# Two-layer transformer trunk with delta-rule scan, attention and squared-ReLU MLP

A Trainium2 kernel in Tile, and a series of changes to it. Each change is traced through the code, then its result is given.

The kernel runs its layers over 1024 rows in eight tiles of 128, with every loop unrolled when the kernel is built. `split` divides a matmul operand into a high and a low part, and `mm3` adds three products of those parts in a PSUM bank. After the output projection, `finish_rows` normalises each row tile and `to_forms` builds the block sums for a seven-product scheme, parking tiles 0 to 3 in the two halves of `raw`. `up_unit5` then runs sixteen units with scratch in the four parts of `X`, and each unit's `last` is deferred by `unit_tail` into the next unit, or past the loop for unit 15. Tracked dependencies and tile slots order the engines, and `To` additionally chains the matmuls of the MLP in code order.

## The inputs

The reference program's inputs, by name, type and shape:

~~~text
x: float32 [1, 1024, 1024]
w_in: float32 [2, 1024, 4896]
conv_w: float32 [2, 5, 1536]
a_log: float32 [2, 2, 8]
dt_bias: float32 [2, 2, 8]
dn_norm_w: float32 [2, 64]
attn_sink: float32 [2, 8]
w_up_a: float32 [2, 512, 1024]
w_up_b: float32 [2, 512, 1024]
w_out: float32 [2, 1024, 1024]
norm_mix_pre: float32 [2, 1024]
norm_mix_post: float32 [2, 1024]
norm_mlp_pre: float32 [2, 1024]
norm_mlp_post: float32 [2, 1024]
w_mlp_in: float32 [2, 1024, 4096]
w_mlp_out: float32 [2, 4096, 1024]
~~~

## The kernel

This version passes the check below. Parts that the changes do not touch are left out, as marked.

~~~python
import numpy as np
from contextlib import ExitStack
import concourse.bass as bass
import concourse.tile as tile
from concourse import mybir
from concourse._compat import with_exitstack
F32 = mybir.dt.float32
F32R = mybir.dt.float32r
BF16 = mybir.dt.bfloat16
AF = mybir.ActivationFunctionType
ALU = mybir.AluOpType
AX = mybir.AxisListType.X
PSUM = bass.MemoryType.PSUM
P = 128
S = 1024
D = 1024
NT = S // P
DEPTH = 2
NH = 8
NPAIR = 4
DFF = 4096
EPS = 1e-6
NEG = -1.0e4
MASKED = -1.0e30
LA_SLOTS = (4, 4, 2, 2)
LOAD_AT = (0, 2, 4)
PREP_AT = (0, 1, 3, 5)
ZIP_AT = ((1, 2, 5, 6), (2, 5, 8, 9), (7, 8, 11, 12), (7, 11, 13, 14))
ATT_EACH = 8
FILL = ((1, 4), 0, 1, 1, 2, 1, 1)
# ... lines 31 to 34 left out
DVE_LO = ("zA00", "zB00", "ub0", "ub1", "ub2", "ub3", "ua0", "ua1", "ua2", "ua3")
C4_BUFS = 5
SC_BUFS = 9
EARLY = 3
TURN_AT = (1, 3, 5, 7)
C_DQ, C_DK, C_DV, C_DZ, C_GT, C_AQ, C_AK, C_AV, C_GA, C_GB = (
# ... lines 41 to 68 left out
def trunk(ctx, tc, x, w_in, conv_w, a_log, dt_bias, dn_norm_w, attn_sink, w_up_a, w_up_b, w_out,
# ... lines 70 to 72 left out
    V, A, G, T, SY = nc.vector, nc.scalar, nc.gpsimd, nc.tensor, nc.sync
    pool = lambda name, bufs=1, **k: tc.tile_pool(name=name, bufs=bufs, reuse_waits="tile", **k)
    cst = ctx.enter_context(tc.tile_pool(name="cst", bufs=1))
    actp = ctx.enter_context(tc.tile_pool(name="actp", bufs=1, side="right"))
    psm = ctx.enter_context(tc.tile_pool(name="psm", bufs=2, space=PSUM))
    psx = ctx.enter_context(tc.tile_pool(name="psx", bufs=2, space=PSUM))
    ax_n = [0]
    def block(i, shape, dt, name):
        return actp.tile(shape, dt, tag=f"act{i}", name=name)
    def act_tile(i, name):
        return block(i, [P, 2, 8, 512], F32R, name)
    def act_form(i, name):
        return block(i, [P, 2, 2, 4, 512], F32R, name)
    mm_n, mm_tags = [0], ["m", "m", "d"]
    def ps_mm(name, tag=None):
        if tag is None:
            tag = mm_tags[mm_n[0] % len(mm_tags)]
            mm_n[0] += 1
        return psm.tile([P, 512], F32, tag=tag, bufs=1 if tag == "d" else 2, name=name)
    def ps_ax(name, tag=None):
        if tag is None:
            tag = ("a", "b", "a", "b", "c")[ax_n[0] % 5]
            ax_n[0] += 1
        return psx.tile([P, 512], F32, tag=tag, bufs=1 if tag == "c" else 2, name=name)
    ident = cst.tile([P, P], F32, name="ident")
    SY.dma_start(ident, c_ident)
    mhalf = cst.tile([P, 16], F32, name="mhalf")
    V.memset(mhalf, -0.5)
    cw = cst.tile([P, 12, 2 * 5], F32, name="cw")
    nsink = cst.tile([P, 2, NH], F32, name="nsink")
    dnw = cst.tile([P, 2, 64], F32, name="dnw")
    dtb = cst.tile([P, 2, 16], F32, name="dtb")
    rate = cst.tile([P, 2, 16], F32, name="rate")
    def params(SY):
        SY.dma_start(nsink, attn_sink.partition_broadcast(P))
        SY.dma_start(dnw, dn_norm_w.partition_broadcast(P))
        SY.dma_start(dtb, dt_bias.rearrange("l d h -> l (d h)").partition_broadcast(P))
        SY.dma_start(rate, a_log.rearrange("l d h -> l (d h)").partition_broadcast(P))
        V.tensor_scalar(nsink, nsink, -1.0, None, ALU.mult)
        V.tensor_scalar(dnw, dnw, 0.5, None, ALU.mult)
        A.activation(rate, rate, AF.Exp)
    class InOrder:
        def __init__(self, eng):
            self.eng, self.last = eng, None
        def __getattr__(self, op):
            def issue(*a, **k):
                ins = getattr(self.eng, op)(*a, **k)
                if self.last is not None:
                    tc.add_manual_dep(ins.ins, self.last.ins.name, mybir.DependencyInfo(
                        mybir.DependencyClass.NoSync, mybir.DependencyReason.DATA), reason="in order")
                self.last = ins
                return ins
            return issue
    def split(dst_hi, dst_lo, src, scale=None):
        if scale is None:
            A.copy(dst_hi, src)
            V.tensor_tensor(dst_lo, src, dst_hi, ALU.subtract)
        else:
            A.activation(dst_hi, src, AF.Copy, scale=scale)
            V.scalar_tensor_tensor(dst_lo, src, scale, dst_hi, ALU.mult, ALU.subtract)
    wu_n = [0]
    def weight_unit(wp, own, src, kk, n, name):
# ... lines 135 to 138 left out
        st = ps_.tile([P, 1024], F32, tag="st", bufs=bs, name="st_" + name)
        SY.dma_start(st[:, :kk * n].rearrange("p (k n) -> p k n", n=n), src)
        w = pw.tile([P, 2, 1024], F32R, tag="whl", bufs=bw, name="w_" + name)
# ... lines 142 to 145 left out
        return hi, lo
    def mm3(o, lh, ll, rh, rl, first, last, eng=T, joins=False):
        eng.matmul(o, lhsT=lh, rhs=rh, start=first, stop=False, skip_group_check=joins)
        eng.matmul(o, lhsT=lh, rhs=rl, start=False, stop=False, skip_group_check=joins)
        eng.matmul(o, lhsT=ll, rhs=rh, start=False, stop=last, skip_group_check=joins)
    def rstd_of(pl, ss, n, inv, tagp, engines=(V, G)):
        ms = pl.tile([P, n], F32, tag=tagp + "ms", bufs=2, name=tagp + "ms")
        engines[0].tensor_scalar(ms, ss, inv, EPS, ALU.mult, ALU.add)
        r = pl.tile([P, n], F32, tag=tagp + "rs", bufs=2, name=tagp + "rs")
        engines[1].tensor_tensor(r, ms, mhalf[:, :n], ALU.pow)
        return r
    def norm_to_T(*a):
        normed_rows(*a)(T)
    def normed_rows(pl, xt, wrow, halves, t, xn, jk, bank=None):
        ss = pl.tile([P, 1], F32, tag="nss", bufs=2, name="nss")
# ... lines 161 to 166 left out
        def turned(eng):
            for q in range(2):
                ps = ps_ax("ps_nT", bank)
                for k in range(4):
                    eng.transpose(ps[:, k * P:(k + 1) * P], xn[:, q, k * P:(k + 1) * P], ident)
                pv = ps.rearrange("p (k n) -> p k n", n=P)
                split(dst[:, 0, 4 * q:4 * q + 4, c0:c0 + P], dst[:, 1, 4 * q:4 * q + 4, c0:c0 + P], pv)
        return turned
    def wrow_tile(pl, src, name):
        w = pl.tile([P, D], F32, tag="wrow", bufs=2, name=name)
        SY.dma_start(w, src.partition_broadcast(P))
        return w
    class Units:
# ... lines 180 to 202 left out
        def want(self, name, loads, width):
            self.index[name] = len(self.specs)
            self.specs.append((loads, width, name))
        def trace(self, eng=SY):
            loads, width, name = self.specs[len(self.live)]
            st = wmain.tile([P, 1024], F32, tag="st", bufs=2, name="st_" + name)
# ... lines 209 to 212 left out
            w = pw.tile([P, 2, 1024], F32R, tag="whl", bufs=bw, name="w_" + name)
# ... lines 214 to 219 left out
        def ahead(self, n):
            while len(self.live) < min(len(self.specs), n):
                self.trace()
        def unit(self, name):
            self.ahead(self.index[name] + 3)
            return self.live[self.index[name]]
# ... lines 226 to 229 left out
    for l in range(depth):
# ... lines 231 to 234 left out
        GR = [dr([2, NT, NH, P], f"GR{k}") for k in range(2)]
# ... lines 236 to 247 left out
        with ExitStack() as whole:
            unit, convs, queries, gates = units.unit, units.convs, units.queries, units.gates
            def win_unit(name):
                w = unit(name)
                return w[:, 0].rearrange("p (k n) -> p k n", n=P), w[:, 1].rearrange("p (k n) -> p k n", n=P)
            def formA(hi, lo, hf, name):
                ps = ps_mm(name)
                for k in range(8):
                    mm3(ps, hi[:, k, :], lo[:, k, :], hT[hf][:, 0, k, :], hT[hf][:, 1, k, :], k == 0, k == 7)
                return ps
            with pool(f"P1_{l}") as p1, ExitStack() as outer, ExitStack() as inner:
                pa = inner.enter_context(pool(f"PA_{l}"))
                Vs = pa.tile([P, NT, 2, 2, 64], F32R, name="Vs")
                dec = p1.tile([P, 2, NPAIR, NT], F32, name="dec")
                gsb = p1.tile([P, NT, 32], F32, name="gsb")
                Ct = p1.tile([P, 2, 2, NPAIR, NT, 2], F32, name="Ct")
                KDt = p1.tile([P, 2, NPAIR, NT, 2], F32, name="KDt")
# ... lines 265 to 284 left out
                wz = pa.tile([P, 512], F32, tag="sc2", bufs=1, name="wz")
                def z_out(ps, n, c0, t):
                    if (t, c0) == (0, 0):
                        V.tensor_copy(wz.rearrange("p (h c) -> p h c", c=64),
                                      dnw[:, l].unsqueeze(1).to_broadcast([P, NH, 64]))
                    zt = pa.tile([P, 512], F32, tag="c4", bufs=C4_BUFS, name="zt")
                    A.activation(zt[:, :n], ps[:, :n], AF.Tanh, scale=0.5)
                    V.scalar_tensor_tensor(zt[:, :n], zt[:, :n], 1.0, ps[:, :n], ALU.add, ALU.mult)
                    V.tensor_tensor(zt[:, :n], zt[:, :n], wz[:, c0:c0 + n], ALU.mult)
                    SY.dma_start(Zd[t * P:(t + 1) * P, c0:c0 + n], zt[:, :n])
                Tz = InOrder(T)
                zs_done = [0]
                def turn_at(n):
                    if l > 0 and n in TURN_AT:
                        turns.pop(0)(Tz)
                normed = [0 if l == 0 else NT]
                def need_tile(t):
                    while normed[0] <= min(t, NT - 1):
                        u = normed[0]
                        normed[0] += 1
                        xn = pa.tile([P, D], F32, tag="c4", bufs=C4_BUFS, name="xn")
                        norm_to_T(pa, xs[:, u], w0, hT, u, xn.rearrange("p (q n) -> p q n", q=2), xn)
                if l == 0:
                    w0 = pa.tile([P, S + 4], F32, tag="pad", bufs=2, name="w0")[:, 0:D]
                    xs = block(2, [P, NT, D], F32, "xs")
                    for o in ORDER0:
                        if o == "w":
                            SYo.dma_start(w0, norm_mix_pre[0].partition_broadcast(P))
                        elif o == "z":
                            units.trace(SYo)
                        elif o == "p":
                            params(SYo)
                        else:
                            SYo.dma_start(xs[:, int(o)], x[0, int(o) * P:(int(o) + 1) * P, :])
                zs = ExitStack()
                units.zpool = zs.enter_context(pool(f"PZ_{l}"))
                units.ahead(5)
                def among(i):
                    return tc.high_priority(tc.cur_priority - marks[i]) if l > 0 and i < len(marks) else ExitStack()
                for hf in range(2):
                    zA = formB("zA", hf)
# ... lines 326 to 329 left out
                    for t, ps in formB("zB", hf):
                        z_out(ps, 176, 336, t)
                        A.copy(gsb[:, t, :], ps[:, 176:208])
                        pv = ps[:, 208:336].rearrange("p (a d) -> p a d", d=64)
                        split(Vs[:, t, :, 0, :], Vs[:, t, :, 1, :], pv)
                zs.close()
                ctr = block(2, [P, 8192], F32R, f"ctr_{l}")
                Qk = ctr[:, 0:4096].rearrange("p (g s) -> p g s", g=4)
                Kk = [ctr[:, 4096 + 2048 * kv:6144 + 2048 * kv].rearrange("p (a s) -> p a s", a=2) for kv in range(2)]
                def key_unit():
                    hi, lo = win_unit("ak")
                    for hf in range(2):
                        ps = formA(hi, lo, hf, "ps_ak")
                        cs = slice(512 * hf, 512 * hf + 512)
                        for kv in range(2):
                            sl, so = slice(64 * kv, 64 * kv + 64), slice(64 - 64 * kv, 128 - 64 * kv)
                            kh, kl = Kk[kv][:, 0, cs], Kk[kv][:, 1, cs]
                            A.copy(kh[sl], ps[sl])
                            A.copy(kh[so], ps[sl])
                            V.tensor_tensor(kl[sl], ps[sl], kh[sl], ALU.subtract)
                            V.tensor_tensor(kl[so], ps[sl], kh[sl], ALU.subtract)
                def query_unit(a):
                    hi, lo = win_unit(f"aq{a}")
                    for hf in range(2):
                        ps = formA(hi, lo, hf, "ps_aq")
                        for e in range(2):
                            g = 2 * (a % 2) + e
                            sl, so = slice(64 * e, 64 * e + 64), slice(64 - 64 * e, 128 - 64 * e)
                            qs = Qk[:, g, 512 * hf:512 * hf + 512]
                            inv_slope = 2.0 ** (2 * a + e + 1)
                            A.activation(qs[sl], ps[sl], AF.Copy, scale=inv_slope)
                            V.scalar_tensor_tensor(qs[so], ps[sl], inv_slope, qs[sl], ALU.mult, ALU.subtract)
                        yield
                key_unit()
                if l == 0:
                    pc = ps_ax("ps_cw")
                    for o, n in ((0, 8), (8, 4)):
                        cwr = pa.tile([10, 1024], F32, tag="c4", bufs=C4_BUFS, name="cwr")
# ... lines 368 to 371 left out
                tri_a = pa.tile([P, 8, P], F32, tag="c4", bufs=C4_BUFS, name="tri_a")
                SY.dma_start(tri_a, c_tri[:, 0:8])
                dsc = pa.tile([P, 1024], F32, tag="c4", bufs=C4_BUFS, name="dsc")
                SY.dma_start(dsc[:, 0:256].rearrange("p (m j) -> p m j", j=P), c_tri[:, 8:10])
                dsd = pa.tile([P, 1024], F32, tag="c4", bufs=C4_BUFS, name="dsd")
# ... lines 377 to 417 left out
                A.activation(KDt, KDt, AF.Exp)
                pd = ps_ax("ps_dec")
                for m in (2, 8):
                    T.matmul(pd[:, 0:P], lhsT=tri[m], rhs=dsd[:, 0:P], start=(m == 2), stop=(m == 8))
# ... lines 422 to 425 left out
                def gate_unit(g, c, halves=(0, 1)):
                    hi, lo = win_unit(f"g{g}{c}")
                    for hf in halves:
                        ps = formA(hi, lo, hf, "ps_gt")
                        tg_ = p1.tile([P, 512], F32, tag="ev", bufs=2, name="tg")
                        A.activation(tg_, ps, AF.Tanh, scale=0.5)
                        SY.dma_start(TGd[g][c][:, 512 * hf:512 * hf + 512], tg_)
                        yield
                def conv_tile(c, name):
                    hi, lo = win_unit(name)
                    pad = pa.tile([P, S + 4], F32, tag="pad", bufs=2, name="pad")
                    G.memset(pad[:, 0:2], 0.0)
                    G.memset(pad[:, S + 2:S + 4], 0.0)
                    for hf in range(2):
                        ps = formA(hi, lo, hf, "ps_cv")
                        A.copy(pad[:, 2 + 512 * hf:2 + 512 * (hf + 1)], ps)
                    cv = pa.tile([P, S], F32, tag="c4", bufs=C4_BUFS, name="cv")
                    wv = cw[:, c, 5 * l:5 * l + 5]
                    A.activation(cv, pad[:, 0:S], AF.Copy, scale=wv[:, 0:1])
                    for j in range(1, 5):
                        V.scalar_tensor_tensor(cv, pad[:, j:j + S], wv[:, j:j + 1], cv, ALU.mult, ALU.add)
                    th = pa.tile([P, S], F32, tag="c4", bufs=C4_BUFS, name="th")
                    A.activation(th, cv, AF.Tanh)
                    V.scalar_tensor_tensor(th, th, 1.0, cv, ALU.add, ALU.mult)
                    return th
                pb = inner.enter_context(pool(f"PB_{l}"))
                biasf = pb.tile([P, 3 * P], F32, tag="sc", bufs=SC_BUFS, name="biasf")
                SY.dma_start(biasf, c_bias)
                biasb = pb.tile([P, 3 * P], BF16, name="biasb")
                V.tensor_copy(biasb, biasf)
                def attn_scores(kv, qb):
# ... lines 457 to 461 left out
                    st = pb.tile([P, 4, 4], F32, tag="ast", bufs=3, name="ast")
# ... lines 463 to 465 left out
                    for g in range(4):
# ... lines 467 to 469 left out
                        sc = pb.tile([P, 3 * P], F32, tag="sc", bufs=SC_BUFS, name="sc")
# ... lines 471 to 487 left out
                def attn_out(kv, qb, scs):
# ... lines 489 to 492 left out
                    for e in range(2):
                        PT = pb.tile([P, 2, 3, 2, P], F32R, tag="PT", bufs=2, name="PT")
# ... lines 495 to 505 left out
                    ot = pb.tile([64, 2, 2, P], F32, tag="ot", bufs=1, name="ot")
                    A.copy(ot, pv[64:128].rearrange("p (a e i) -> p a e i", a=2, e=2))
                    os_ = pb.tile([P, 2, P], F32, tag="os", bufs=2, name="os")
# ... lines 509 to 513 left out
                def attention(kv):
                    prev = None
                    for qb in range(NT):
                        scs = None
                        for r_ in attn_scores(kv, qb):
                            scs = r_
                            yield
                        if prev is not None:
                            yield from attn_out(*prev)
                        prev = (kv, qb, scs)
                    yield from attn_out(*prev)
                def conv_unit(nm):
                    j, p = "qkv".index(nm[1]), int(nm[2])
                    th = conv_tile(4 * j + p, nm)
                    tm = pa.tile([P, NT, P], F32, tag="c4", bufs=C4_BUFS, name="tm")
                    for q in range(2):
# ... lines 530 to 536 left out
                        sq = pb.tile([P, 512], F32, tag="sq", bufs=1, name="sq")
                        A.activation(sq, ps, AF.Square)
                        ss = pb.tile([P, 8], F32, tag="l2s", bufs=2, name="l2s")
# ... lines 540 to 545 left out
                    SY.dma_start((TMd[j][p] if j < 2 else Vvd[p]).rearrange("t p c -> p t c"), tm)
                def dense(units):
                    for nm, _ in units:
                        if nm[0] == "a":
                            yield from query_unit(int(nm[2]))
                        else:
                            conv_unit(nm)
                            yield
# ... lines 554 to 561 left out
                KQall = pk.tile([P, NPAIR, NT, 2, P], F32, tag="kq", name="KQ")
# ... lines 563 to 566 left out
                def pair_load(p):
                    for j in (1, 0):
                        tms[p, j] = p1b.tile([P, NT, P], F32, tag="tm", bufs=2, name="tm")
                        SY.dma_start(tms[p, j], TMd[j][p].rearrange("t p c -> p t c"))
# ... lines 571 to 576 left out
                Lraw, Xs, O32, Psb = (p1b.tile([P, 32, 32], F32, name=n) for n in ("Lraw", "Xs", "O32", "Psb"))
                tmpx = p1b.tile([P, 256], F32, name="tmpx")
                def pair_prep(p):
                    KQ = KQs[p]
# ... lines 581 to 586 left out
                    for tg in range(4):
                        ts_ = slice(2 * tg, 2 * tg + 2)
                        es = []
                        for d in range(2):
                            g2 = p1b.tile([P, 4, P], F32, tag="gcb", bufs=4, name="g2")
# ... lines 592 to 620 left out
                def gather(q, d):
                    Lx = Lxs[d]
                    for b in range(4):
                        src = LKd[d][2 * q:2 * q + 2, :, :, 32 * b:32 * b + 32, 32 * b:32 * b + 32]
                        SY.dma_start((Lx, Lraw)[d][32 * b:32 * b + 32], src.rearrange("r t h j i -> (r t h) j i"))
                    if d == 1:
                        A.copy(Lx, Lraw.rearrange("p j i -> p i j"))
                def inverse(q, d):
                    Lx, Xi = Lxs[d], Xis[d]
                    A.activation(Xi, (Lx.rearrange("p j i -> p i j"), Lraw)[d], AF.Copy, scale=-1.0)
                    G.memset(Xi.rearrange("p i c -> p (i c)")[:, 0:1024:33], 1.0)
                    for k in range(1, 31):
                        n, m = 31 - k, k
                        tv = tmpx[:, :n * m].rearrange("p (i c) -> p i c", c=m)
                        V.tensor_tensor(tv, Lx[:, k, k + 1:32].unsqueeze(2).to_broadcast([P, n, m]),
                                        Xi[:, k, 0:m].unsqueeze(1).to_broadcast([P, n, m]), ALU.mult)
                        V.tensor_tensor(Xi[:, k + 1:32, 0:m], Xi[:, k + 1:32, 0:m], tv, ALU.subtract)
# ... lines 638 to 683 left out
                for hf in range(2):
                    for kv in range(2):
                        ob = p1b.tile([P, 4, 2, P], F32, tag="tm", bufs=2, name="ob")
# ... lines 687 to 695 left out
                def blocks(step):
                    b = slots[step % 2][:, 0:6144].rearrange("p (d x) -> p d x", d=2)
                    part = lambda o, n, c: b[:, :, o:o + n].rearrange("p d (r c) -> p d r c", c=c)
                    return part(0, 512, P), part(512, 512, P), part(1024, 512, P), part(1536, 512, 64), part(2048, 1024, P)
                def load(what, step):
# ... lines 701 to 703 left out
                    for d in range(2):
# ... lines 705 to 720 left out
                        else:
                            if step in (1, 2):
                                eg = p2.tile([P, NPAIR, P], F32, tag="t2", bufs=T2_BUFS, name="eg")
                            else:
                                eg = p1.tile([P, NPAIR, P], F32, tag="ev", bufs=2, name="eg")
# ... lines 726 to 731 left out
                def gate_load():
                    c = len(tbs)
                    if c == 0:
                        tbs.append([p1.tile([P, 512], F32, tag="ev", bufs=2, name="tb0") for hf in range(2)])
                        for hf in range(2):
                            SYo.dma_start(tbs[0][hf], TGd[1][0][:, 512 * hf:512 * hf + 512])
                    elif c < 8:
                        tb = p2.tile([P, S], F32, tag="tb", bufs=2, name="tb")
                        SYo.dma_start(tb, TGd[1][c])
                        tbs.append([tb[:, 0:512], tb[:, 512:1024], tb])
# ... lines 742 to 751 left out
                St = p2.tile([P, 2, NPAIR, P], F32, name="St")
# ... lines 753 to 756 left out
                def finish_o(step):
                    os_ = [oacc(tile_of(step, d)) for d in range(2)]
                    zs = []
                    for d in range(2):
                        zs.append(p2.tile([P, 512], F32, tag="t2", bufs=T2_BUFS, name="zs"))
# ... lines 762 to 764 left out
                    sqs = [p2.tile([P, 512], F32, tag="t2", bufs=T2_BUFS, name="osq") for d in range(2)]
# ... lines 766 to 770 left out
                    for d, o in enumerate(os_):
                        Vo.tensor_tensor(zs[d], o, zs[d], ALU.mult)
                        ss = p2.tile([P, NH], F32, tag="oss", bufs=2, name="oss")
# ... lines 774 to 790 left out
                def prep_step(step):
                    if step >= NT:
                        return
                    for d in range(2 if step > 0 else 0):
                        t, eg = tile_of(step, d), kqes[step, d]
                        kqe = p2.tile([P, NPAIR, 2, P], F32, tag="kqe", bufs=2, name="kqe")
# ... lines 797 to 803 left out
                def scan_step(step):
# ... lines 805 to 810 left out
                    R = [bank(ps_ax("ps_scR", "a")) for d in range(2)]
                    Vb = [ps_ax("ps_scV", "b") for d in range(2)]
                    Vp = [bank(x) for x in Vb]
                    SU = [x[:, 0:256].rearrange("p (r c) -> p r c", c=64) for x in Vb]
                    rs = p2.tile([P, 2, NPAIR, P], F32, tag="rs", bufs=1, name="rs")
                    vn = p2.tile([P, 2, NPAIR, P], F32, tag="vn", bufs=1, name="vn")
# ... lines 817 to 830 left out
                    O = [bank(ps_ax("ps_scO", "c")), bank(ps_mm("ps_scO", "d"))]
# ... lines 832 to 872 left out
                def up_unit(name):
                    return unit(name).rearrange("p a (k n) -> p a k n", n=256)
                def up_steps(w_, cc, src, hf, name, eng=T, parts=((0, 512),)):
                    ps = ps_mm(name, "m")
                    cs = slice(cc * P, (cc + 1) * P)
                    for a, b in parts:
                        hs = slice(512 * hf + a, 512 * hf + b)
                        for k in range(4):
                            mm3(ps[:, a:b], w_[:, 0, k, cs], w_[:, 1, k, cs], src[:, 0, k, hs], src[:, 1, k, hs],
                                k == 0, k == 3, eng)
                            yield ps
                def up_mm(*a):
                    *_, ps = up_steps(*a)
                    return ps
# ... lines 887 to 904 left out
                def fill(n):
                    for _ in range(n):
                        next(filler, None)
# ... lines 908 to 914 left out
                for step in range(NT):
# ... lines 916 to 926 left out
                    if last:
                        oaT = pk.tile([P, 2, 4, S], F32R, tag="kq", name="oaT")
# ... lines 929 to 974 left out
                with pool(f"P3_{l}", side="right") as p3:
                    mT = [act_tile(1, "mT0"), act_tile(2, "mT1")]
                    for c2_ in range(4):
                        w_ = up_unit(f"ua{c2_}")
                        for cc in range(2):
                            c = 2 * c2_ + cc
                            for hf in range(2):
                                parts = ((0, 512),) if c > 0 else (((P, 512), (0, P)), ((0, 384), (384, 512)))[hf]
                                ps = up_mm(w_, cc, oaT, hf, "ps_ua", T, parts)
                                ta = p3.tile([P, 512], F32, tag="ta", bufs=6, name="ta")
                                SY.dma_start(ta, TGd[0][c][:, 512 * hf:512 * hf + 512])
                                mb = p3.tile([P, 512], F32, tag="mb", bufs=6, name="mb")
# ... lines 987 to 991 left out
        with pool(f"P5_{l}", side="right") as p5, ExitStack() as both:
# ... lines 993 to 996 left out
            F4 = xp.tile([P, 2, 4, 512], F32R, tag="e2", bufs=1, name="F4")
            t4 = [F4[:, h] for h in range(2)]
            raw = xp.tile([P, 2, 2, 4, P], F32, tag="e1", bufs=1, name="raw")
            def to_forms(t, xn):
                c0 = (t % 4) * P
                cs = slice(c0, c0 + P)
                r11, r21 = (raw[:, t % 2, q] for q in range(2))
                pvs = []
                for q in range(2):
                    ps = ps_ax("ps_nT", "ab"[q])
                    for k in range(4):
                        T.transpose(ps[:, k * P:(k + 1) * P], xn[:, (4 * q + k) * P:(4 * q + k + 1) * P], ident)
                    pvs.append(ps.rearrange("p (k n) -> p k n", n=P))
                    if t < 4:
                        split(F1[:, q, 0, :, cs], F1[:, q, 1, :, cs], pvs[q])
                        A.copy((r11, r21)[q], pvs[q])
                if t < 4:
                    return
                p12, p22 = pvs
                s2, s3 = (small().rearrange("p (k n) -> p k n", n=P) for _ in range(2))
                form = lambda f: (f[0][:, :, cs], f[1][:, :, cs])
                A.copy(form(b22)[0], p22)
                V.tensor_tensor(r11, p12, r11, ALU.subtract)
                A.copy(form(t1)[0], r11)
                V.tensor_tensor(form(b22)[1], p22, form(b22)[0], ALU.subtract)
                V.tensor_tensor(s2, p22, r11, ALU.subtract)
                A.copy(s3, p12)
                V.tensor_tensor(form(t1)[1], r11, form(t1)[0], ALU.subtract)
                V.tensor_tensor(r21, r21, s2, ALU.subtract)
                V.tensor_tensor(s3, p22, s3, ALU.subtract)
                for f, v in ((t2, s2), (t3, s3), (t4, r21)):
                    split(*form(f), v)
            def whl(i=None):
                if i is None:
                    i = wu_n[0] % 5
                    wu_n[0] += 1
                pw, bw = (wmain, 3) if i < 3 else (xp, 2)
                return pw.tile([P, 2, 1024], F32R, tag="whl", bufs=bw, name="w_m")
            def halves(src, n, w=None):
                w = whl() if w is None else w
                hi, lo = (w[:, h, 0:n].rearrange("p (k n) -> p k n", n=src.shape[-1]) for h in range(2))
                split(hi, lo, src)
                return hi, lo
            def small():
                return p5.tile([P, 512], F32, tag="sf", bufs=2, name="sf")
            def row_tile(name):
                return p5.tile([P, D], F32, tag="t4", bufs=4, name=name)
            def big_tile(name):
                return xp.tile([P, 1, 4, 512], F32, tag="sw", bufs=2, name=name)
            wrow = big_tile("wrow").rearrange("p a k n -> p (a k n)")
            wpost, wpre = wrow[:, 0:D], wrow[:, D:2 * D]
            SY.dma_start(wpost, norm_mix_post[l].partition_broadcast(P))
            SY.dma_start(wpre, norm_mlp_pre[l].partition_broadcast(P))
            xts = big_tile("xts").rearrange("p a k n -> p (a k n)")
            wo = w_out[l].rearrange("(k p) c -> p k c", p=P)
            def finish_rows(t, mo, ss2):
                xt = xts[:, (t % 2) * D:(t % 2 + 1) * D]
                SY.dma_start(xt, x_src[t * P:(t + 1) * P, :])
                ss = p5.tile([P, 1], F32, tag="ms1", bufs=2, name="ms1")
                V.tensor_tensor(ss, ss2[:, 0:1], ss2[:, 1:2], ALU.add)
                r = rstd_of(p5, ss, 1, 1.0 / D, "p")
                V.scalar_tensor_tensor(mo, mo, r[:, 0:1], wpost, ALU.mult, ALU.mult)
                V.tensor_tensor(xt, xt, mo, ALU.add)
                SY.dma_start(X1d[t * P:(t + 1) * P, :], xt)
                ss = p5.tile([P, 1], F32, tag="nss", bufs=2, name="nss")
                A.activation(mo, xt, AF.Square, accum_out=ss)
                r = rstd_of(p5, ss, 1, 1.0 / D, "n")
                V.scalar_tensor_tensor(mo, xt, r[:, 0:1], wpre, ALU.mult, ALU.mult)
                to_forms(t, mo)
            late = []
            for group in ((0, 1, 4, 5), (2, 3, 6, 7)):
                mos = [row_tile("mo") for _ in range(4)]
                sss = [p5.tile([P, 2], F32, tag="mss", bufs=6, name="mss") for _ in range(4)]
                for ch in range(2):
                    wos = []
                    for u in range(4):
                        st = wmain.tile([P, 2, 512], F32, tag="st", bufs=2, name="st_wo")
                        SY.dma_start(st, wo[:, 2 * u:2 * u + 2, 512 * ch:512 * ch + 512])
                        wos.append(halves(st, 1024))
                    for tq, t in enumerate(group):
                        ps = ps_mm("ps_wo")
                        hi, lo = (mT[t // 4][:, h, :, (t % 4) * P:(t % 4 + 1) * P] for h in range(2))
                        for k in range(8):
                            uh, ul = wos[k // 2]
                            mm3(ps, hi[:, k], lo[:, k], uh[:, k % 2, :], ul[:, k % 2, :], k == 0, k == 7)
                        mo = mos[tq][:, 512 * ch:512 * ch + 512]
                        A.copy(mo, ps)
                        A.activation(ps_ax("ps_jk", "c"), mo, AF.Square, accum_out=sss[tq][:, ch:ch + 1])
                        if ch == 1:
                            late.append((t, mos[tq], sss[tq]))
                            if t < 6:
                                finish_rows(*late.pop(0))
            with ExitStack():
                To = InOrder(T)
                w1v = w_mlp_in[l].rearrange("(k p) f -> p k f", p=P)
                w2v = w_mlp_out[l].rearrange("(q two p) c -> two p q c", two=2, p=P)
                NU = DFF // 256
                def wsum():
                    return wmain.tile([P, 2, 4, P], F32, tag="st", bufs=2, name="st_s")
                def forms_first(u):
                    st = wmain.tile([P, 8, P], F32, tag="st", bufs=2, name="st_e")
                    SY.dma_start(st, w1v[:, :, 256 * u:256 * u + P])
                    return halves(st, 1024)
                def load_unit(u):
                    st = big_tile("st_w1").rearrange("p a k n -> p (a k n)").rearrange("p (k n) -> p k n", n=256)
                    SY.dma_start(st, w1v[:, :, 256 * u:256 * u + 256])
                    return st
                def forms_rest(st):
                    a11, a12, a21, a22 = (st[:, 4 * j:4 * j + 4, P * i:P * i + P] for i in range(2) for j in range(2))
                    e, s = wsum(), wsum()
                    V.tensor_tensor(e[:, 0], a21, a22, ALU.add)
                    V.tensor_tensor(e[:, 1], a11, a21, ALU.subtract)
                    V.tensor_tensor(s[:, 0], e[:, 0], a11, ALU.subtract)
                    V.tensor_tensor(s[:, 1], a12, s[:, 0], ALU.subtract)
                    s13 = halves(e.rearrange("p a k n -> p (a k) n"), 1024)
                    s24 = halves(s.rearrange("p a k n -> p (a k) n"), 1024)
                    return s13, s24, halves(a22, 512)
                def product(bank, w, o, b, first):
                    for k in range(4):
                        mm3(bank, w[0][:, o + k, :], w[1][:, o + k, :], b[0][:, k, :], b[1][:, k, :],
                            first and k == 0, k == 3, To, not first)
                def u_tile():
                    return row_tile("uo")
                def squared(dst, src):
                    V.scalar_tensor_tensor(dst, src, 0.0, src, ALU.max, ALU.mult)
                lo5, hi5 = slice(0, 512), slice(512, 1024)
                b11, b21 = ([F1[:, q, h] for h in range(2)] for q in range(2))
                early = []
                def early_second():
                    wa, a, uo = early[-1]
                    product(a, wa, 4, b21, False)
                    A.copy(uo[:, lo5], a)
                for u in range(EARLY):
                    wa, a, uo = forms_first(u), ps_mm("ps_a"), u_tile()
                    product(a, wa, 0, b11, True)
                    A.copy(uo[:, hi5], a)
                    if early:
                        early_second()
                    early.append((wa, a, uo))
                    if late:
                        finish_rows(*late.pop(0))
                early_second()
                tail = []
                def unit_tail():
                    if tail:
                        tail.pop()()
                def begin(u):
                    st = load_unit(u)
                    wa = None if u < EARLY else halves(st[:, :, 0:P], 1024)
                    return (wa,) + forms_rest(st)
                def chain_c(u, w, x):
                    c = ps_mm("ps_c", "m")
                    product(c, w[1], 0, t1, True)
                    A.copy(x, c)
                    return c
                def more_c(c, w):
                    product(c, w[2], 4, b22, False)
                def up_unit5(u, w=None, c=None, x=None):
                    if w is None:
                        w = begin(u)
                    wa, s13, s24, w22 = w
                    was_early = u < EARLY
                    a = ps_ax("ps_a", "a")
                    if was_early:
                        uo = early[u][2]
                    else:
                        b = ps_ax("ps_b", "b")
                        uo = u_tile()
                        product(a, wa, 0, b11, True)
                        unit_tail()
                        A.copy(X[0], a)
                        product(b, wa, 4, b21, True)
                        V.tensor_tensor(uo[:, lo5], X[0], b, ALU.add)
                    def chain(dst):
                        if was_early:
                            V.tensor_tensor(dst, X[0], a, ALU.add)
                        else:
                            A.copy(dst, a)
                    ready = c is not None
                    if not ready:
                        x = X[2 + u % 2]
                        c = chain_c(u, w, x)
                    if was_early:
                        unit_tail()
                        A.copy(X[0], uo[:, hi5])
                    product(a, s24, 0, t2, was_early)
                    chain(X[1])
                    if not ready:
                        more_c(c, w)
                    V.tensor_tensor(uo[:, hi5], X[1], c, ALU.add)
                    squared(uo, uo)
                    SY.dma_start(FUd["A11"][u], uo[:, lo5])
                    product(a, s13, 4, t3, False)
                    chain(X[1])
                    ut = u_tile()
                    V.tensor_tensor(ut[:, hi5], X[1], x, ALU.add)
                    def last():
                        product(a, w22, 0, t4, False)
                        if was_early:
                            V.tensor_tensor(ut[:, lo5], X[0], a, ALU.add)
                        else:
                            A.copy(ut[:, lo5], a)
                        squared(ut, ut)
                        SY.dma_start(FUd["A12"][u], ut[:, lo5])
                        SY.dma_start(FUd["A22"][u], ut[:, hi5])
                        a11, a21, a12, a22 = uo[:, lo5], uo[:, hi5], ut[:, lo5], ut[:, hi5]
                        f1, f2, f4 = small(), small(), uo[:, lo5]
                        V.tensor_tensor(f1, a21, a22, ALU.add)
                        V.tensor_tensor(a21, a11, a21, ALU.subtract)
                        V.tensor_tensor(f2, f1, a11, ALU.subtract)
                        V.tensor_tensor(f4, a12, f2, ALU.subtract)
                        for f, v in (("S1", f1), ("S3", a21), ("S2", f2), ("S4", f4)):
                            SY.dma_start(FUd[f][u], v)
                    tail.append(last)
                Xt = xp.tile([P, 1, 4, 512], F32, tag="e1", bufs=1, name="X")
                X = [Xt[:, 0, i] for i in range(4)]
                ws = [begin(u) for u in range(2)]
                xs_ = [X[2], X[3]]
                cs_ = []
                for w, x in zip(ws, xs_):
                    cs_.append(chain_c(0, w, x))
                    more_c(cs_[-1], w)
                for u in range(NU):
                    up_unit5(u, *((ws[u], cs_[u], xs_[u]) if u < 2 else ()))
                unit_tail()
                acc = block(2, [P, 4, 4, 512], F32, "acc")
                NGR = 4
                sl_n = [0]
                def a_slot(final):
                    i = sl_n[0]
                    sl_n[0] += 1
                    if i % 4 < 2 or final:
                        return big_tile("fa")[:, 0]
                    return xp.tile([P, 1, 4, 512], F32, tag=("e2", "e1")[i % 2], bufs=1, name="fa")[:, 0]
                if not last_layer:
                    hT = [None, None]
                wrows = {}
                def mlp_finish(t):
                    i, tq = divmod(t, 4)
                    if i == 1:
                        marks.append(tc.cur_priority)
                    a = acc[:, 2 * i:2 * i + 2, tq]
                    flat = lambda v: v.rearrange("p (a n) -> p a n", a=2)
                    xt = u_tile()
                    SY.dma_start(xt, X1d[t * P:(t + 1) * P, :])
                    junk = lambda: p5.tile([P, D], BF16, tag="sf", bufs=2, name="jk")
                    jk = junk()
                    ss = p5.tile([P, 1], F32, tag="fs1", bufs=2, name="fs1")
                    A.activation(flat(jk), a, AF.Square, accum_out=ss)
                    r = rstd_of(p5, ss, 1, 1.0 / D, "f")
                    V.scalar_tensor_tensor(a, a, r[:, 0:1], flat(wrows["post"]), ALU.mult, ALU.mult)
# ... lines 1248 to 1258 left out
                def granule(x, h, ending):
                    w = None
                    if ending and not ends:
                        both_ = xp.tile([P, 2, 2, 1024], F32R, tag="e2", bufs=1, name="w_e")
                        ends.extend([None, None, both_[:, 0], both_[:, 1]])
                    if ending:
                        w = ends[wu_n[0] % 4]
                        wu_n[0] += 1
                        if w is None:
                            w = whl(4)
                    return halves(x[:, 2 * h:2 * h + 2], 1024, w)
                PRODUCTS = (("M2", "A12", "B21", "c", True, 0), ("M1", "A11", "B11", "a", True, 0),
# ... lines 1271 to 1330 left out
def drain(g):
    for _ in g:
        pass
def weave(*gens, each):
    gens = [[g, n] for g, n in zip(gens, each)]
    while gens:
        for e in list(gens):
            for _ in range(e[1]):
                if next(e[0], StopIteration) is StopIteration:
                    gens.remove(e)
                    break
_INS = ['x', 'w_in', 'conv_w', 'a_log', 'dt_bias', 'dn_norm_w', 'attn_sink', 'w_up_a', 'w_up_b', 'w_out',
        'norm_mix_pre', 'norm_mix_post', 'norm_mlp_pre', 'norm_mlp_post', 'w_mlp_in', 'w_mlp_out']
_OUTS = [((1, 1024, 1024), 'float32')]
def kernel(**inputs):
# ... lines 1346 to 1352 left out
    def add(name, a):
        arrays[f"in_{name}_dram"] = a
        args.append(nc.dram_tensor(f"in_{name}_dram", a.shape, _mybir.dt.from_np(a.dtype), kind="ExternalInput").ap())
# ... lines 1356 to 1359 left out
    for i, (shape, dtype) in enumerate(_OUTS):
        dt = _mybir.dt.from_np(_np.dtype(dtype))
        args.append(nc.dram_tensor(f"out_{i}_dram", shape, dt, kind="ExternalOutput").ap())
# ... lines 1363 to 1368 left out
~~~

## The check

Each version is built for the chip and then run in the instruction-level simulator with its race detector on. The run must end, and the outputs must be finite and agree with the reference within bounds. A version can fail by a data race (a PSUM bank conflict among them), a semaphore race, a deadlock, NaN or inf, wrong values, a read of memory that it has not written, or a refusal by the build. The simulator fills memory that was never written with NaN and refuses most reads of bytes that still belong to an earlier tile. Tile gives a tile its slot at its first write; tiles of one tag take their slots in the order in which the code first writes them, while other ready work may be reordered; a deadlock over slots is found when the kernel is built.

## Change 1, to the kernel above

~~~diff
--- before.py
+++ after.py
@@ -1174,7 +1174,7 @@
                             A.copy(dst, a)
                     ready = c is not None
                     if not ready:
-                        x = X[2 + u % 2]
+                        x = X[3]
                         c = chain_c(u, w, x)
                     if was_early:
                         unit_tail()
@@ -1208,14 +1208,14 @@
                         for f, v in (("S1", f1), ("S3", a21), ("S2", f2), ("S4", f4)):
                             SY.dma_start(FUd[f][u], v)
                     tail.append(last)
-                Xt = xp.tile([P, 1, 4, 512], F32, tag="e1", bufs=1, name="X")
-                X = [Xt[:, 0, i] for i in range(4)]
                 ws = [begin(u) for u in range(2)]
-                xs_ = [X[2], X[3]]
+                xs_ = [small(), small()]
                 cs_ = []
                 for w, x in zip(ws, xs_):
                     cs_.append(chain_c(0, w, x))
                     more_c(cs_[-1], w)
+                Xt = xp.tile([P, 1, 4, 512], F32, tag="e1", bufs=1, name="X")
+                X = [Xt[:, 0, i] for i in range(4)]
                 for u in range(NU):
                     up_unit5(u, *((ws[u], cs_[u], xs_[u]) if u < 2 else ()))
                 unit_tail()
~~~

The change places the first two units' `chain_c` copies in `small()` tiles, allocates `Xt` after those chains, and gives every later unit `X[3]` as its `x`. Two things are to be checked: whether each unit's sum into `ut` reads `X[3]` before the next `chain_c` overwrites it, and whether the "sf" slots held by `xs_` can be released to `f1` and `f2` without a circular wait.

Units 2 to 15 write `X[3]` at `A.copy(x, c)` in `chain_c`. Its only reader is `V.tensor_tensor(ut[:, hi5], X[1], x, ALU.add)`, which stands before the next unit's `chain_c`, so the tracked write-after-read dependency orders them. `last` does not read `x`. This place holds.

Tag "sf" has two slots, and `xs_` fills both. Unit 0's sum into `ut` frees one. In unit 1, `unit_tail()` runs unit 0's `last`, and `f1` takes that slot. `f2` needs another: `f1` stays until `V.tensor_tensor(f2, f1, a11, ALU.subtract)` has read it, and `xs_[1]` stays until unit 1's sum into `ut`.

That sum is the first write of unit 1's `ut` under tag "t4", which has four slots. They hold the `uo` of early units 0, 1 and 2 and unit 0's `ut`. Unit 0's pair is needed until `f4`, computed from `f2`, is written. So `f2` waits for `xs_[1]`, `xs_[1]` for unit 1's sum, the sum for a "t4" slot, and that slot for `f2`. The circle closes and the build deadlocks.

Verdict: it deadlocks.

Result: the version deadlocked.

~~~text
DeadlockException: Deadlock detected!
Tile fb1_11546 (needed by I-11547, InstDMACopy from kernel.py::1281) is waiting for a slot of tag 'act1' of pool 'actp' (bufs=1); all of that tag's slots are held by mT0_7687.
Tile fb0_11059 (needed by I-11060, InstDMACopy from kernel.py::1281) is waiting for a slot of tag 'act0' of pool 'actp' (bufs=1); all of that tag's slots are held by F1_8075.
Tile sf_9173 (needed by I-9176, InstTensorTensor from kernel.py::1206) is waiting for a slot of tag 'sf' (without tag= or offset=, a tile's tag is its name) of pool 'P5_0' (bufs=2); all of that tag's slots are held by sf_9068, sf_9172.
Tile uo_9212 (needed by I-9213, InstTensorTensor from kernel.py::1192) is waiting for a slot of tag 't4' of pool 'P5_0' (bufs=4); all of that tag's slots are held by uo_8852, uo_8916, uo_8993, uo_9153.
[cut]
~~~

## Change 2, to the kernel above

This one passes the check and is taken as given; some later changes start from it.

~~~diff
--- before.py
+++ after.py
@@ -304,8 +304,10 @@
                         normed[0] += 1
                         xn = pa.tile([P, D], F32, tag="c4", bufs=C4_BUFS, name="xn")
                         norm_to_T(pa, xs[:, u], w0, hT, u, xn.rearrange("p (q n) -> p q n", q=2), xn)
+                zs = ExitStack()
+                units.zpool = zs.enter_context(pool(f"PZ_{l}"))
                 if l == 0:
-                    w0 = pa.tile([P, S + 4], F32, tag="pad", bufs=2, name="w0")[:, 0:D]
+                    w0 = units.zpool.tile([P, D], F32, name="w0")
                     xs = block(2, [P, NT, D], F32, "xs")
                     for o in ORDER0:
                         if o == "w":
@@ -316,8 +318,6 @@
                             params(SYo)
                         else:
                             SYo.dma_start(xs[:, int(o)], x[0, int(o) * P:(int(o) + 1) * P, :])
-                zs = ExitStack()
-                units.zpool = zs.enter_context(pool(f"PZ_{l}"))
                 units.ahead(5)
                 def among(i):
                     return tc.high_priority(tc.cur_priority - marks[i]) if l > 0 and i < len(marks) else ExitStack()
@@ -433,7 +433,7 @@
                         yield
                 def conv_tile(c, name):
                     hi, lo = win_unit(name)
-                    pad = pa.tile([P, S + 4], F32, tag="pad", bufs=2, name="pad")
+                    pad = pb.tile([P, S + 4], F32, tag="pad", bufs=2, name="pad")
                     G.memset(pad[:, 0:2], 0.0)
                     G.memset(pad[:, S + 2:S + 4], 0.0)
                     for hf in range(2):
@@ -1024,8 +1024,13 @@
                 V.tensor_tensor(form(t1)[1], r11, form(t1)[0], ALU.subtract)
                 V.tensor_tensor(r21, r21, s2, ALU.subtract)
                 V.tensor_tensor(s3, p22, s3, ALU.subtract)
-                for f, v in ((t2, s2), (t3, s3), (t4, r21)):
-                    split(*form(f), v)
+                def rest():
+                    for f, v in ((t2, s2), (t3, s3), (t4, r21)):
+                        split(*form(f), v)
+                if t < NT - 1:
+                    rest()
+                else:
+                    later.append(rest)
             def whl(i=None):
                 if i is None:
                     i = wu_n[0] % 5
@@ -1063,7 +1068,7 @@
                 r = rstd_of(p5, ss, 1, 1.0 / D, "n")
                 V.scalar_tensor_tensor(mo, xt, r[:, 0:1], wpre, ALU.mult, ALU.mult)
                 to_forms(t, mo)
-            late = []
+            late, later = [], []
             for group in ((0, 1, 4, 5), (2, 3, 6, 7)):
                 mos = [row_tile("mo") for _ in range(4)]
                 sss = [p5.tile([P, 2], F32, tag="mss", bufs=6, name="mss") for _ in range(4)]
@@ -1110,7 +1115,7 @@
                     V.tensor_tensor(s[:, 1], a12, s[:, 0], ALU.subtract)
                     s13 = halves(e.rearrange("p a k n -> p (a k) n"), 1024)
                     s24 = halves(s.rearrange("p a k n -> p (a k) n"), 1024)
-                    return s13, s24, halves(a22, 512)
+                    return s13, s24, a22
                 def product(bank, w, o, b, first):
                     for k in range(4):
                         mm3(bank, w[0][:, o + k, :], w[1][:, o + k, :], b[0][:, k, :], b[1][:, k, :],
@@ -1143,7 +1148,9 @@
                 def begin(u):
                     st = load_unit(u)
                     wa = None if u < EARLY else halves(st[:, :, 0:P], 1024)
-                    return (wa,) + forms_rest(st)
+                    return [wa, *forms_rest(st)]
+                def last_form(w):
+                    w[3] = halves(w[3], 512)
                 def chain_c(u, w, x):
                     c = ps_mm("ps_c", "m")
                     product(c, w[1], 0, t1, True)
@@ -1154,6 +1161,7 @@
                 def up_unit5(u, w=None, c=None, x=None):
                     if w is None:
                         w = begin(u)
+                        last_form(w)
                     wa, s13, s24, w22 = w
                     was_early = u < EARLY
                     a = ps_ax("ps_a", "a")
@@ -1216,6 +1224,10 @@
                 for w, x in zip(ws, xs_):
                     cs_.append(chain_c(0, w, x))
                     more_c(cs_[-1], w)
+                for more in later:
+                    more()
+                for w in ws:
+                    last_form(w)
                 for u in range(NU):
                     up_unit5(u, *((ws[u], cs_[u], xs_[u]) if u < 2 else ()))
                 unit_tail()
@@ -1225,7 +1237,7 @@
                 def a_slot(final):
                     i = sl_n[0]
                     sl_n[0] += 1
-                    if i % 4 < 2 or final:
+                    if i < 4 or i % 4 < 2 or final:
                         return big_tile("fa")[:, 0]
                     return xp.tile([P, 1, 4, 512], F32, tag=("e2", "e1")[i % 2], bufs=1, name="fa")[:, 0]
                 if not last_layer:
~~~

## Change 3, to the kernel above

~~~diff
--- before.py
+++ after.py
@@ -1187,9 +1187,9 @@
                     squared(uo, uo)
                     SY.dma_start(FUd["A11"][u], uo[:, lo5])
                     product(a, s13, 4, t3, False)
-                    chain(X[1])
+                    chain(X[2])
                     ut = u_tile()
-                    V.tensor_tensor(ut[:, hi5], X[1], x, ALU.add)
+                    V.tensor_tensor(ut[:, hi5], X[2], x, ALU.add)
                     def last():
                         product(a, w22, 0, t4, False)
                         if was_early:
~~~

The change makes `up_unit5` put the chain value after the `t3` product in `X[2]` instead of `X[1]`, and sum `ut[:, hi5]` from there. Two things are to be checked: whether `x` still holds the value that `chain_c` copied when that sum reads it, for even and odd `u`, and whether `X[2]` is read by that sum before a later unit writes it.

`chain_c` has put its copy in `x` before the sum: `xs_` gives `X[2]` to unit 0 and `X[3]` to unit 1, and `x = X[2 + u % 2]` gives `X[2]` to every later even unit. The changed line `chain(X[2])` stands before `V.tensor_tensor(ut[:, hi5], X[2], x, ALU.add)`. In an even unit it writes the very storage that `x` names. Both inputs of the sum are then the chain value, so the sum is twice that value and the `chain_c` copy is lost unread. In an odd unit `x` is `X[3]` and the sum is right.

`X[2]` is next written by a later unit, in its `chain_c` or its `chain(X[2])`. Both stand after the sum, and the tracked write-after-read dependency holds them back. This place holds, so nothing races and nothing waits in a circle.

The fault is in the arithmetic of the eight even units. Their `ut[:, hi5]` is squared, stored to `FUd["A22"]` and folded into the block sums, so the MLP and the output are wrong.

Verdict: it gives wrong values.

Result: the version gave wrong values.

~~~text
output 0 (1, 1024, 1024): relative error 7.579e-01 (under 2e-2 is asked for); farthest at (0, 1008, 688): -156.322509765625 for 132.15614318847656
~~~

## Change 4, to the kernel above

~~~diff
--- before.py
+++ after.py
@@ -1216,6 +1216,8 @@
                 for w, x in zip(ws, xs_):
                     cs_.append(chain_c(0, w, x))
                     more_c(cs_[-1], w)
+                Xt = xp.tile([P, 1, 4, 512], F32, tag="e1", bufs=1, name="X")
+                X = [Xt[:, 0, i] for i in range(4)]
                 for u in range(NU):
                     up_unit5(u, *((ws[u], cs_[u], xs_[u]) if u < 2 else ()))
                 unit_tail()
~~~

The change allocates a second `Xt` under tag "e1" and rebinds `X` to it after the first two `chain_c` calls, leaving `xs_` on the first tile. Two things are to be checked: whether `up_unit5` and `last` read each `X` element from the tile in which it was written, and whether all reads through `xs_` can finish before the second `Xt` needs the single "e1" slot.

`up_unit5` and `last` look up `X` when they are called, which is after the rebinding. `X[0]`, `X[1]` and the `X[2 + u % 2]` of units 2 to 15 are therefore written and read in the second tile. Units 0 and 1 receive their `x` as an argument, from the first tile, where `chain_c` wrote it. Every element is read from the tile that holds it.

Tag "e1" has `bufs=1`. The first tile owns that slot from the copies in `chain_c`, and keeps it until both sums `V.tensor_tensor(ut[:, hi5], X[1], x, ALU.add)` of units 0 and 1 have read their `x`. The second tile's first write is `A.copy(X[0], uo[:, hi5])` in unit 0.

In unit 0, `chain(X[1])` reads that `X[0]`, and the sum reads that `X[1]` together with the old `x`. So the copy waits for the slot, the slot for the sum, the sum for `X[1]`, and `X[1]` for the copy. These are data dependencies, which no reordering can break. Two tiles need one slot at once, and the build deadlocks.

Verdict: it deadlocks.

Result: the version deadlocked.

~~~text
DeadlockException: Deadlock detected!
Tile fb1_11545 (needed by I-11546, InstDMACopy from kernel.py::1283) is waiting for a slot of tag 'act1' of pool 'actp' (bufs=1); all of that tag's slots are held by mT0_7687.
Tile fb0_11058 (needed by I-11059, InstDMACopy from kernel.py::1283) is waiting for a slot of tag 'act0' of pool 'actp' (bufs=1); all of that tag's slots are held by F1_8075.
Tile st_w1_9315 (needed by I-9316, InstDMACopy from kernel.py::1102) is waiting for a slot of tag 'sw' of pool 'X_0' (bufs=2); all of that tag's slots are held by st_w1_9051, st_w1_9213.
Tile w_m_9065 (needed by I-9066, InstTensorCopy from kernel.py::128) is waiting for a slot of tag 'whl' of pool 'X_0' (bufs=2); all of that tag's slots are held by w_m_9042, w_m_9062.
[cut]
~~~

## Change 5, on top of change 2

~~~diff
--- before.py
+++ after.py
@@ -1060,8 +1060,7 @@
                 ss = p5.tile([P, 1], F32, tag="ms1", bufs=2, name="ms1")
                 V.tensor_tensor(ss, ss2[:, 0:1], ss2[:, 1:2], ALU.add)
                 r = rstd_of(p5, ss, 1, 1.0 / D, "p")
-                V.scalar_tensor_tensor(mo, mo, r[:, 0:1], wpost, ALU.mult, ALU.mult)
-                V.tensor_tensor(xt, xt, mo, ALU.add)
+                V.scalar_tensor_tensor(xt, mo, r[:, 0:1], xt, ALU.mult, ALU.add)
                 SY.dma_start(X1d[t * P:(t + 1) * P, :], xt)
                 ss = p5.tile([P, 1], F32, tag="nss", bufs=2, name="nss")
                 A.activation(mo, xt, AF.Square, accum_out=ss)
@@ -1085,8 +1084,8 @@
                             uh, ul = wos[k // 2]
                             mm3(ps, hi[:, k], lo[:, k], uh[:, k % 2, :], ul[:, k % 2, :], k == 0, k == 7)
                         mo = mos[tq][:, 512 * ch:512 * ch + 512]
-                        A.copy(mo, ps)
-                        A.activation(ps_ax("ps_jk", "c"), mo, AF.Square, accum_out=sss[tq][:, ch:ch + 1])
+                        V.tensor_tensor(mo, ps, wpost[:, 512 * ch:512 * ch + 512], ALU.mult)
+                        A.activation(ps_ax("ps_jk", "c"), ps, AF.Square, accum_out=sss[tq][:, ch:ch + 1])
                         if ch == 1:
                             late.append((t, mos[tq], sss[tq]))
                             if t < 6:
@@ -1116,9 +1115,9 @@
                     s13 = halves(e.rearrange("p a k n -> p (a k) n"), 1024)
                     s24 = halves(s.rearrange("p a k n -> p (a k) n"), 1024)
                     return s13, s24, a22
-                def product(bank, w, o, b, first):
+                def product(bank, w, o, b, first, cols=slice(0, 512)):
                     for k in range(4):
-                        mm3(bank, w[0][:, o + k, :], w[1][:, o + k, :], b[0][:, k, :], b[1][:, k, :],
+                        mm3(bank[:, cols], w[0][:, o + k, :], w[1][:, o + k, :], b[0][:, k, cols], b[1][:, k, cols],
                             first and k == 0, k == 3, To, not first)
                 def u_tile():
                     return row_tile("uo")
@@ -1133,9 +1132,14 @@
                     A.copy(uo[:, lo5], a)
                 for u in range(EARLY):
                     wa, a, uo = forms_first(u), ps_mm("ps_a"), u_tile()
-                    product(a, wa, 0, b11, True)
-                    A.copy(uo[:, hi5], a)
-                    if early:
+                    for c0, c1 in ((0, 256), (256, 512)) if u == 0 else ((0, 512),):
+                        cols = slice(c0, c1)
+                        product(a, wa, 0, b11, True, cols)
+                        A.copy(uo[:, 512 + c0:512 + c1], a[:, cols])
+                        if u == 0:
+                            product(a, wa, 4, b21, False, cols)
+                            A.copy(uo[:, cols], a[:, cols])
+                    if u > 1:
                         early_second()
                     early.append((wa, a, uo))
                     if late:
~~~

The change multiplies `wpost` into `mo` as the bank is evacuated, squares `ps` directly, and runs early unit 0's two products in two column halves. Two things are to be checked: whether `sss` and `finish_rows` still give the same normalised row, and whether columns 0 to 255 of `a` are fully accumulated and copied to `uo` before the second half's `start=True` matmul reaches that bank.

`sss` accumulated the squares of a copy of `ps`, and now it accumulates the squares of `ps` itself, before any weight. `mo` becomes `ps` times `wpost`, and `V.scalar_tensor_tensor(xt, mo, r[:, 0:1], xt, ALU.mult, ALU.add)` gives `mo * r + xt`: the same three factors and the same residual. The vector multiply has a single PSUM input, and tracked bank dependencies keep its read of `ps` apart from the scalar engine's.

For unit 0, columns 0 to 255 get the `b11` product, its copy to `uo`, the `b21` product and its copy, all before the second half starts. `To` chains the matmuls, and bank tracking orders the copies against the next matmul. The Trainium skill's page "PSUM — Partial Sum Buffer" says a first matmul clears the `has_written` bits of the whole bank but not the data. No later matmul of this group adds to columns 0 to 255, so the cleared bits cost nothing.

`if u > 1:` then runs unit 1's second product in trip 2, and the call after the loop runs unit 2's. Each unit gets both products once.

Verdict: it passes the check.

Result: the version passed the check.

## Change 6, on top of change 2

~~~diff
--- before.py
+++ after.py
@@ -1195,9 +1195,9 @@
                     squared(uo, uo)
                     SY.dma_start(FUd["A11"][u], uo[:, lo5])
                     product(a, s13, 4, t3, False)
-                    chain(X[1])
+                    chain(X[2])
                     ut = u_tile()
-                    V.tensor_tensor(ut[:, hi5], X[1], x, ALU.add)
+                    V.tensor_tensor(ut[:, hi5], X[2], x, ALU.add)
                     def last():
                         product(a, w22, 0, t4, False)
                         if was_early:
@@ -1208,7 +1208,7 @@
                         SY.dma_start(FUd["A12"][u], ut[:, lo5])
                         SY.dma_start(FUd["A22"][u], ut[:, hi5])
                         a11, a21, a12, a22 = uo[:, lo5], uo[:, hi5], ut[:, lo5], ut[:, hi5]
-                        f1, f2, f4 = small(), small(), uo[:, lo5]
+                        f1, f2, f4 = X[1], small(), small()
                         V.tensor_tensor(f1, a21, a22, ALU.add)
                         V.tensor_tensor(a21, a11, a21, ALU.subtract)
                         V.tensor_tensor(f2, f1, a11, ALU.subtract)
~~~

The change moves the chain value after the `t3` product to `X[2]`, and in `last` takes `X[1]` for `f1` and a `small()` tile for `f4`. Two things are to be checked: whether `X[1]` is free from the write of `f1` until its store to `FUd["S1"]` has read it, and whether `x` still holds its `chain_c` copy when `ut[:, hi5]` is summed.

Within a unit, `chain(X[1])` after the `t2` product is read by `V.tensor_tensor(uo[:, hi5], X[1], c, ALU.add)`, and `X[1]` is then idle. The unit's `last` runs in the next unit's `unit_tail()`, which stands before that unit's own `chain(X[1])`. `f1` is written there and read by `f2` and by the store to `FUd["S1"]`. The tracked dependencies make the next write of `X[1]` wait for both reads, the store included. `f2` and `f4` use the two "sf" slots. This place holds.

The `x` of unit 0 is `xs_[0]`, which is `X[2]`, and later even units take `X[2]` from `x = X[2 + u % 2]`. `chain(X[2])` follows the `t3` product and writes that storage. The next instruction, `V.tensor_tensor(ut[:, hi5], X[2], x, ALU.add)`, then adds the chain value to itself.

The `chain_c` copy is destroyed before its only reader. Odd units keep theirs in `X[3]`. Eight of the sixteen units therefore put a wrong `ut[:, hi5]` through `squared` and into `FUd["A22"]` and the block sums, and the output is wrong.

Verdict: it gives wrong values.

Result: the version gave wrong values.

~~~text
output 0 (1, 1024, 1024): relative error 7.579e-01 (under 2e-2 is asked for); farthest at (0, 1008, 688): -156.32240295410156 for 132.15614318847656
~~~

## Change 7, on top of change 5

~~~diff
--- before.py
+++ after.py
@@ -1199,9 +1199,9 @@
                     squared(uo, uo)
                     SY.dma_start(FUd["A11"][u], uo[:, lo5])
                     product(a, s13, 4, t3, False)
-                    chain(X[1])
+                    chain(X[2])
                     ut = u_tile()
-                    V.tensor_tensor(ut[:, hi5], X[1], x, ALU.add)
+                    V.tensor_tensor(ut[:, hi5], X[2], x, ALU.add)
                     def last():
                         product(a, w22, 0, t4, False)
                         if was_early:
@@ -1212,7 +1212,7 @@
                         SY.dma_start(FUd["A12"][u], ut[:, lo5])
                         SY.dma_start(FUd["A22"][u], ut[:, hi5])
                         a11, a21, a12, a22 = uo[:, lo5], uo[:, hi5], ut[:, lo5], ut[:, hi5]
-                        f1, f2, f4 = small(), small(), uo[:, lo5]
+                        f1, f2, f4 = X[1], small(), small()
                         V.tensor_tensor(f1, a21, a22, ALU.add)
                         V.tensor_tensor(a21, a11, a21, ALU.subtract)
                         V.tensor_tensor(f2, f1, a11, ALU.subtract)
~~~

The change uses `X[2]` for the chain value that feeds `ut[:, hi5]`, and lets `last` build `f1` in `X[1]` and `f4` in a `small()` tile. Two things are to be checked: whether `X[2]` and the unit's `x` are distinct storage in every unit at that sum, and whether the deferred `last` finishes with `X[1]` before the following unit's `chain(X[1])` overwrites it.

At the sum, one operand is `X[2]`, written by `chain(X[2])` one step earlier, and the other is `x`. For unit 1 and the later odd units `x` is `X[3]`, so the two are distinct. For unit 0 `x` is `xs_[0]`, that is `X[2]`, and `x = X[2 + u % 2]` gives `X[2]` for units 2, 4 and on to 14. There the write of the chain value replaces what `A.copy(x, c)` left. The sum reads one storage twice and yields double the chain value, without the `c` term.

`X[1]` is last read in its unit by the sum into `uo[:, hi5]`. `last` reuses it for `f1` in the next unit's `unit_tail()`, ahead of that unit's `chain(X[1])`. That overwrite has tracked dependencies on the read for `f2` and on the store to `FUd["S1"]`, so it waits for both. This place holds, and `f2` and `f4` fit in two "sf" slots.

The first place decides. All accesses are ordered, so no race arises, but the even units' `ut[:, hi5]` is wrong and carries into `FUd["A22"]`, the block sums and the output.

Verdict: it gives wrong values.

Result: the version gave wrong values.

~~~text
output 0 (1, 1024, 1024): relative error 7.579e-01 (under 2e-2 is asked for); farthest at (0, 1008, 688): -156.32241821289062 for 132.15614318847656
~~~

## Change 8, to the kernel above

~~~diff
--- before.py
+++ after.py
@@ -1174,7 +1174,7 @@
                             A.copy(dst, a)
                     ready = c is not None
                     if not ready:
-                        x = X[2 + u % 2]
+                        x = X[3]
                         c = chain_c(u, w, x)
                     if was_early:
                         unit_tail()
~~~

The change makes every unit that computes its own `chain_c` keep the copy in `X[3]`, where units formerly alternated between `X[2]` and `X[3]`. Two things are to be checked: whether each unit's sum into `ut[:, hi5]`, unit 1's through `xs_` included, reads `X[3]` before the next unit's `chain_c` writes it, and whether the deferred `last` needs no value from `X[3]`.

Units 0 and 1 get `X[2]` and `X[3]` through `xs_`, written before the loop. Units 2 to 15 run `chain_c(u, w, x)` with `x` as `X[3]`. Each unit reads its `x` once, in `V.tensor_tensor(ut[:, hi5], X[1], x, ALU.add)`. Unit 1's sum stands before unit 2's `chain_c`, and every later sum before the next unit's. The write `A.copy(x, c)` therefore carries a tracked write-after-read dependency on the preceding sum. That sum needs only its own `X[1]`, its `x` and a "t4" slot for `ut`, which an earlier unit's `last` releases. The product of that `last` and the `t3` product behind `X[1]` precede the next unit's `chain_c` in the `To` chain, so the wait is not circular.

`last` is the part of a unit that runs after the next unit has begun. It reads bank `a`, `w22`, `t4`, `uo` and `ut`, and for early units `X[0]`. Its scratch is two `small()` tiles and both halves of `uo`. It neither reads nor writes `X[3]`, so a new `chain_c` copy there cannot disturb it.

Each `x` lives from its copy to its sum without an overwrite, and all sixteen units sum the right values.

Verdict: it passes the check.

Result: the version passed the check.

## Change 9, to the kernel above

~~~diff
--- before.py
+++ after.py
@@ -1064,7 +1064,9 @@
                 V.scalar_tensor_tensor(mo, xt, r[:, 0:1], wpre, ALU.mult, ALU.mult)
                 to_forms(t, mo)
             late = []
-            for group in ((0, 1, 4, 5), (2, 3, 6, 7)):
+            for hf in range(2):
+                if hf == 1:
+                    F2 = act_form(1, "F2")
                 mos = [row_tile("mo") for _ in range(4)]
                 sss = [p5.tile([P, 2], F32, tag="mss", bufs=6, name="mss") for _ in range(4)]
                 for ch in range(2):
@@ -1073,12 +1075,13 @@
                         st = wmain.tile([P, 2, 512], F32, tag="st", bufs=2, name="st_wo")
                         SY.dma_start(st, wo[:, 2 * u:2 * u + 2, 512 * ch:512 * ch + 512])
                         wos.append(halves(st, 1024))
-                    for tq, t in enumerate(group):
+                    for tq in range(4):
+                        t = 4 * hf + tq
                         ps = ps_mm("ps_wo")
-                        hi, lo = (mT[t // 4][:, h, :, (t % 4) * P:(t % 4 + 1) * P] for h in range(2))
                         for k in range(8):
                             uh, ul = wos[k // 2]
-                            mm3(ps, hi[:, k], lo[:, k], uh[:, k % 2, :], ul[:, k % 2, :], k == 0, k == 7)
+                            mm3(ps, mT[hf][:, 0, k, tq * P:(tq + 1) * P], mT[hf][:, 1, k, tq * P:(tq + 1) * P],
+                                uh[:, k % 2, :], ul[:, k % 2, :], k == 0, k == 7)
                         mo = mos[tq][:, 512 * ch:512 * ch + 512]
                         A.copy(mo, ps)
                         A.activation(ps_ax("ps_jk", "c"), mo, AF.Square, accum_out=sss[tq][:, ch:ch + 1])
~~~

The change processes the output rows as tiles 0 to 3 and then 4 to 7, and calls `act_form(1, "F2")` before the second half. Two things are to be checked: whether `F2` under tag `act1` conflicts with no remaining read of `mT[0]`, and whether `raw[:, t % 2]` still holds the values of tile `t - 4` when `to_forms` handles each `t` from 4 on.

`mT[0]` comes from `act_tile(1, "mT0")`, tag `act1`, and `mT[1]` from `act_tile(2, "mT1")`. With `hf` 0 the matmuls read `mT[0]` alone, and with `hf` 1 `mT[1]` alone. `F2 = act_form(1, "F2")` stands after the last output-projection matmul that reads `mT[0]`, but `b22` and `t1` are halves of `mT[0]` too, and the MLP matmuls read them later. A slot is given at the first write, and the code never writes or reads `F2`, so it takes no slot and nothing waits for it. This place holds.

`raw` has two halves, picked by `raw[:, t % 2, q]`. For `t < 4`, `A.copy((r11, r21)[q], pvs[q])` stores the tile there. The rows now finish in the order 0, 1, 2, 3, so tile 2 overwrites tile 0's values and tile 3 overwrites tile 1's, before either has been used.

Tile 4 then runs `V.tensor_tensor(r11, p12, r11, ALU.subtract)` on tile 2's values, and tile 5 on tile 3's. Tile 6 finds what tile 4 left in place, and tile 7 what tile 5 left. All accesses are ordered, so nothing races. The parts of `t1` to `t4` built from `r11` and `r21` mix unrelated rows, and the output is wrong.

Verdict: it gives wrong values.

Result: the version gave wrong values.

~~~text
output 0 (1, 1024, 1024): relative error 1.003e+00 (under 2e-2 is asked for); farthest at (0, 331, 921): -130.5093536376953 for 142.92433166503906
~~~
